# A change to a kernel

A Trainium2 kernel in Tile for eight cores. Each change is traced through the code before it is run; then its result is given, and at the end why.

## The inputs

From the reference program:

~~~python
D_MODEL = 1024
BATCH = 1
SEQ = 512
DEPTH = 2
HEAD_DIM = 64
SB_HEADS = 8
SB_WIDTH = SB_HEADS * HEAD_DIM
CONV_CH = 512
CONV_WIDTH = 3
ATT_HEADS = 16
KV_HEADS = 4
GQA_REP = ATT_HEADS // KV_HEADS
ATT_WIDTH = ATT_HEADS * HEAD_DIM
KV_WIDTH = KV_HEADS * HEAD_DIM
IDX_HEADS = 8
IDX_DIM = 64
TOPK_MAX = 256
REL_BUCKETS = 32
REL_MAX_DIST = 128
FFN_HIDDEN = ((-(-8 * D_MODEL // 3) + 255) // 256) * 256
QBLOCK = 128
EPS = 1e-6
N_EVEN = (DEPTH + 1) // 2
N_ODD = DEPTH // 2
EVEN_IN = 3 * SB_WIDTH + 3 * CONV_CH
ODD_IN = ATT_WIDTH + 2 * KV_WIDTH + IDX_HEADS * IDX_DIM + IDX_DIM + IDX_HEADS
kernel_name = "hybrid_stickbreak_shortconv_dsa_block"
_drawn_inputs = setup_float32
def setup_float32(seed: int = 0) -> dict:
    key = jax.random.key(0)
    ks = jax.random.split(key, 14)
    f32 = jnp.float32
    nrm = lambda k, shape, fan_in: jax.random.normal(k, shape, f32) * fan_in ** -0.5
    return {
        'x': jax.random.normal(ks[0], (BATCH, SEQ, D_MODEL), f32),
        'norm_mix': 1.0 + 0.01 * jax.random.normal(ks[1], (DEPTH, D_MODEL), f32),
        'norm_ffn': 1.0 + 0.01 * jax.random.normal(ks[2], (DEPTH, D_MODEL), f32),
        'ev_w_in': nrm(ks[3], (N_EVEN, D_MODEL, EVEN_IN), D_MODEL),
        'ev_conv_w': nrm(ks[4], (N_EVEN, CONV_WIDTH, CONV_CH), CONV_WIDTH),
        'ev_w_out': nrm(ks[5], (N_EVEN, SB_WIDTH + CONV_CH, D_MODEL), SB_WIDTH + CONV_CH),
        'od_w_in': nrm(ks[6], (N_ODD, D_MODEL, ODD_IN), D_MODEL),
        'od_q_gain': 1.0 + 0.01 * jax.random.normal(ks[7], (N_ODD, HEAD_DIM), f32),
        'od_k_gain': 1.0 + 0.01 * jax.random.normal(ks[8], (N_ODD, HEAD_DIM), f32),
        'od_w_out': nrm(ks[9], (N_ODD, ATT_WIDTH, D_MODEL), ATT_WIDTH),
        'rel_bias': 0.5 * jax.random.normal(ks[10], (REL_BUCKETS, ATT_HEADS), f32),
        'ffn_w_gate': nrm(ks[11], (DEPTH, D_MODEL, FFN_HIDDEN), D_MODEL),
        'ffn_w_up': nrm(ks[12], (DEPTH, D_MODEL, FFN_HIDDEN), D_MODEL),
        'ffn_w_down': nrm(ks[13], (DEPTH, FFN_HIDDEN, D_MODEL), FFN_HIDDEN),
    }
def setup_float32(seed=0):
    import zlib
    import numpy as np
    out = dict(_drawn_inputs(seed))
    spreads = {}
    factors = {'norm_mix': 3.191,
     'norm_ffn': 12.887,
     'od_q_gain': 48.44,
     'od_k_gain': 54.881,
     'rel_bias': 8.0}
    for name, (base, spread) in spreads.items():
        noise = np.random.default_rng([zlib.crc32(name.encode()), seed]).standard_normal(out[name].shape)
        drawn = base * np.exp(spread * noise) if base else spread * noise
        out[name] = __import__('jax').numpy.asarray(drawn.astype(out[name].dtype))
    for name, factor in factors.items():
        out[name] = (out[name] * factor).astype(out[name].dtype)
    return out
def setup_inputs():
    return {k: jnp.asarray(v).astype(jnp.bfloat16) for k, v in setup_float32(0).items()}
~~~

## The kernel

This version passes the check below. Parts that the changes do not touch are left out, as marked.

~~~python
import math
import numpy as np
import ml_dtypes
from contextlib import ExitStack
import concourse.bass as bass
from concourse import mybir
AF = mybir.ActivationFunctionType
ALU = mybir.AluOpType
AX = mybir.AxisListType
BF = mybir.dt.bfloat16
F16 = mybir.dt.float16
F32 = mybir.dt.float32
G = [list(range(8))]
CORE = ("core_a", "core_b", "hbm")
NEG = -1.0e30
EPS = 1e-6
ROUNDS = 7
HEADS = [(gp * 8 + r, gp * 8 + 4 + r) for gp in range(2) for r in range(4)]
LNEXP = "natural_log_exp_and_others"
def input_shard_spec():
    return {
        "ev_conv_w": (None, None, CORE),
        "ffn_w_gate": (None, None, CORE),
        "ffn_w_up": (None, None, CORE),
        "ffn_w_down": (None, CORE, None),
    }
def _bucket_of(dist):
    d = np.maximum(dist, 1).astype(np.float32)
    large = 16 + (np.log(d / np.float32(16)) / np.float32(math.log(8.0)) * np.float32(16)).astype(np.int32)
    large = np.minimum(large, 31)
    return np.where(dist < 16, dist, large)
# ... lines 32 to 34 left out
    block = ((i[:, None] // 64) == (i[None, :] // 64))
    ones = np.ones((128, 128))
    anti = ((i[:, None] // 16) == (i[None, :] // 16)) * ((i[:, None] % 16) + (i[None, :] % 16) == 15)
    pairT = np.zeros((128, 128))
    pairT[:64] = same[:64]
    tri = -8.0 * (i[:, None] >= i[None, :])
    cmask = np.where(i[:, None] < i[None, :], 0.0, NEG)
    pairn = same * np.where(i[None, :] < 64, 1.0, -1.0)
    sel = np.zeros((128, 2, 4, 8, 16))
    for c in range(4):
        for f in range(16):
            for h in range(2):
                sel[64 * h + 16 * c + f, h, c, :, f] = NEG
    carry = (i[:, None] < 64) * (i[None, :] == i[:, None] + 64)
    cols = [tri, -8.0 * ones, cmask, ones, block, anti, pairT, same, pairn, sel.reshape(128, 1024), carry]
    return np.concatenate(cols, 1).astype(ml_dtypes.bfloat16)
def _constsf():
    i = np.arange(128)
    same = ((i[:, None] % 64) == (i[None, :] % 64)).astype(float)
    lo = np.repeat(np.where(i >= 64, -1.0, 0.0)[:, None], 128, 1)
    half = (i // 64)[:, None]
    off = np.zeros((128, ROUNDS + 1, 2))
    st = np.zeros((128, ROUNDS))
    for r in range(ROUNDS):
        st[:, r] = 1.01 * 5.0 ** -(r + 1)
        off[:, r, 0] = (1 + 2 * half[:, 0]) * st[:, r]
        off[:, r, 1] = (2 + 2 * half[:, 0]) * st[:, r]
    dif = off[:, 1:] - off[:, :-1, 0:1]
    dif[:, -1, 1] = dif[:, -1, 0] + st[:, -1]
    return np.concatenate([same, lo, off[:, 0] - 0.005, dif.reshape(128, -1), st], 1).astype(np.float32)
def kernel(tc, ins, outs):
    nc = tc.nc
    out = outs[0]
    x = ins["x"]
    ident_d = nc.inline_tensor(np.eye(128).astype(ml_dtypes.bfloat16), name="ident_c")
    cst_d = nc.inline_tensor(_consts(), name="cst")
    cstf_d = nc.inline_tensor(_constsf(), name="cstf")
    q_i = np.arange(512)
    causal_d = nc.inline_tensor(np.where(q_i[None, :] <= q_i[:, None], 0.0, NEG).astype(ml_dtypes.bfloat16), name="causal")
    onehot = np.zeros((32, 512), np.float32)
    onehot[_bucket_of(511 - q_i), q_i] = 1.0
    onehot_d = nc.inline_tensor(onehot.astype(ml_dtypes.bfloat16), name="onehot")
    es = ExitStack()
    with es:
        W = es.enter_context(tc.sbuf_pool(name="w", bufs=1))
        A = es.enter_context(tc.sbuf_pool(name="a", bufs=1))
        P = es.enter_context(tc.psum_pool(name="p", bufs=1))
        D = es.enter_context(tc.tile_pool(name="d", bufs=1, space=bass.MemoryType.DRAM))
        pid = nc.sync.partition_id()
        def ps(tag, shape=None, dt=F32):
            return P.tile(shape or [128, 512], dt, name="ps_" + tag, tag=tag)
        def sb(name, shape, dt=BF, tag=None):
            return A.tile(shape, dt, name=name, tag=tag or name)
        def fit(name, tag, cap, shape, dt=BF):
            t = A.tile([128, cap], dt, name=name, tag=tag)
            n = math.prod(shape[1:])
            ap = t[0:shape[0], 0:n]
            if len(shape) == 3:
                ap = ap.rearrange("p (a b) -> p a b", a=shape[1])
            elif len(shape) == 4:
                ap = ap.rearrange("p (a b c) -> p a b c", a=shape[1], b=shape[2])
            return ap
        pin = tc.keep_in_program_order
        def pin_pool():
            sends = [i for i in nc.cur_bb.bb.instructions if "RemoteDMA" in type(i).__name__]
            if len(sends) > 1:
                tc.add_manual_dep(sends[-1], sends[-2].name,
                                  mybir.DependencyInfo(mybir.DependencyClass.NoSync, mybir.DependencyReason.DATA), reason="send order")
        def coll(o, i, **kw):
            with tc.collective(replica_groups=G, shared_outs=[o], sems=1) as cc:
                inc = cc.remote_dma_broadcast_einops(o, i, remote_sem=cc.sems[0], **kw)
                cc.wait_inc(cc.sems[0], inc, acquire=[o])
        tc.keep_in_program_order(nc.scalar.preload_act_table_set(LNEXP))
        xn = [fit(f"xn{i}", f"og{i}", 1024, [128, 1024]) for i in range(4)]
        ident_t = W.tile([128, 128], BF, name="ident")
        nc.gpsimd.dma_start(out=ident_t[:], in_=ident_d[:, :])
        ident = ident_t[:]
        gsrc = W.tile([32, 128], BF, name="gsrc")
        nc.scalar.dma_start(out=gsrc[0:16, :], in_=ins["norm_mix"].rearrange("l (k p) -> (l k) p", p=128))
        nc.scalar.dma_start(out=gsrc[16:32, :], in_=ins["norm_ffn"].rearrange("l (k p) -> (l k) p", p=128))
        for t in range(4):
            nc.sync.dma_start(out=xn[t][:], in_=x[0, t * 128:(t + 1) * 128, :])
        w0 = W.tile([128, 4096], BF, name="w0", tag="bias")[:, 0:3072].rearrange("p (k s c) -> p k s c", k=8, s=6)
        win = ins["ev_w_in"]
        for slot, sec in ((0, 0), (1, 3), (2, 1), (3, 4), (4, 2), (5, 5)):
            nc.sync.dma_start(
                out=w0[:, :, slot, :],
                in_=win[0, :, bass.ds(pid * 64 + sec * 512, 64)].rearrange("(k p) c -> p k c", p=128))
        C = W.tile([128, 2304], BF, name="C")
        nc.sync.dma_start(out=C[:, 0:384], in_=cst_d[:, 0:384])
        tri, m8, cmask, ones, block, anti, pairT, same, pairn = (C[:, 128 * k:128 * (k + 1)] for k in range(9))
        carry = C[:, 2176:2304]
        sel = C[:, 1152:2176].rearrange("p (h c m) -> p h c m", h=2, c=4)
        cw = W.tile([128, 3], BF, name="cw")
        xo = A.tile([128, 1024], BF, name="xo", tag="qs")[0:64]
        for c in range(4):
            nc.sync.dma_start(out=xo[16 * c:16 * c + 16, :], in_=x[0, bass.ds(pid * 16 + 128 * c, 16), :])
        nc.sync.dma_start(out=C[:, 384:1152], in_=cst_d[:, 384:1152])
        wo0 = W.tile([128, 8, 1024], BF, name="wo0", tag="wo")
        for hf in range(2):
            for q4 in range(4):
                nc.sync.dma_start(out=wo0[hf * 64:(hf + 1) * 64, 2 * q4:2 * q4 + 2, :],
                                  in_=ins["ev_w_out"][0, hf * 512 + q4 * 128:hf * 512 + (q4 + 1) * 128, :].rearrange("(c p) n -> p c n", p=64))
        wg = W.tile([128, 8, 384], BF, name="wg")
        wu = W.tile([128, 8, 384], BF, name="wu")
        wd = W.tile([128, 3, 1024], BF, name="wd")
        nc.gpsimd.memset(wg[:, :, 352:384], 0.0)
        nc.gpsimd.memset(wu[:, :, 352:384], 0.0)
        nc.gpsimd.memset(wd[96:128, 2, :], 0.0)
        def load_up(l, ks=range(4)):
            for k in ks:
                for t_, nm in ((wg, "ffn_w_gate"), (wu, "ffn_w_up")):
                    nc.sync.dma_start(out=t_[:, 2 * k:2 * k + 2, 0:352], in_=ins[nm][l, k * 256:(k + 1) * 256, :].rearrange("(k p) c -> p k c", p=128))
        def load_down(l):
            for k in range(2):
                nc.sync.dma_start(out=wd[:, k, :], in_=ins["ffn_w_down"][l, k * 128:(k + 1) * 128, :])
            nc.sync.dma_start(out=wd[0:96, 2, :], in_=ins["ffn_w_down"][l, 256:352, :])
        cm = W.tile([64, 512], BF, name="cm")
        for c in range(4):
            nc.sync.dma_start(out=cm[16 * c:16 * c + 16, :], in_=causal_d[bass.ds(pid * 16 + 128 * c, 16), :])
        load_up(0, (0, 1))
        cstf = W.tile([128, 258 + 3 * ROUNDS], F32, name="cstf")
        qkg = W.tile([128, 2], BF, name="qkg")
        rb = W.tile([32, 16], BF, name="rb")
        oh = W.tile([32, 512], BF, name="oh")
        nc.gpsimd.dma_start(out=cw[64:128, :], in_=ins["ev_conv_w"][0].rearrange("t c -> c t"))
        nc.gpsimd.dma_start(out=rb[:], in_=ins["rel_bias"][:, :])
        nc.gpsimd.dma_start(out=oh[:], in_=onehot_d[:, :])
        for hf in range(2):
            nc.gpsimd.dma_start(out=qkg[hf * 64:(hf + 1) * 64, 0:1], in_=ins["od_q_gain"].rearrange("o d -> d o"))
            nc.gpsimd.dma_start(out=qkg[hf * 64:(hf + 1) * 64, 1:2], in_=ins["od_k_gain"].rearrange("o d -> d o"))
        w1v = ins["od_w_in"][0].rearrange("(k p) c -> p k c", p=128)
        w1 = W.tile([128, 8, 2120], BF, name="w1")
        wid = W.tile([128, 8, 2, 64], BF, name="wid")
        gate_d = D.tile([8, 64], BF, name="gate_d")
        def after(n, ap, keep=lambda i: i):
            g = keep(nc.sync.dma_start(out=gate_d[n:n + 1, 0:ap.shape[1]], in_=ap))
            return tc.issue_after(g.ins)
        epsb = W.tile([128, 1], F32, name="epsb")
        nc.vector.memset(epsb[:], EPS)
        warm = W.tile([128, 512], BF, name="warm")
        nc.vector.memset(warm[:], 0.0)
        def warmup(n, lhsT=None, rhs=None, tag="t1"):
            pw_ = ps(tag)
            for _ in range(n):
                nc.tensor.matmul(pw_[:] if lhsT is None else pw_[0:lhsT.shape[1], :], lhsT if lhsT is not None else warm[:, 0:128], rhs if rhs is not None else warm[:], start=True, stop=True)
        mm = lambda *a, **k: pin(nc.tensor.matmul(*a, **k))
        act = lambda *a, **k: pin(nc.scalar.activation(*a, **k))
        dve = nc.vector
        ss = A.tile([128, 4], F32, name="ss")
        lnv = A.tile([128, 4], F32, name="lnv")
        rs = A.tile([128, 4], F32, name="rs")
        ptb = [[ps("z%d" % (2 * h + k), [128, 4, 256], BF) for k in range(2)] for h in range(2)]
        xTh = [A.tile([128, 8, 256], BF, name=f"xT{h}", tag=("xT", "xTb")[h]) for h in range(2)]
        pw0 = ps("t1")
        def square(t, eng):
            junk = sb("junk%d" % (t % 2), [128, 1024], BF, tag=("hl", "hr")[t % 2])
            if eng == 0:
                act(junk[:], xn[t][:], AF.Square, accum_out=ss[:, t:t + 1])
            else:
                pin(dve.scalar_tensor_tensor(out=junk[:], in0=xn[t][:], scalar=1.0, in1=xn[t][:],
                                             op0=ALU.mult, op1=ALU.mult, accum_out=ss[:, t:t + 1]))
        def fill0(n):
            for _ in range(n):
                mm(pw0[:], warm[:, 0:128], warm[:], start=True, stop=True)
        def turn_x(t):
            h, o = divmod(t, 2)
            for kt in range(8):
                pin(nc.tensor.transpose(ptb[h][kt // 4][:, kt % 4, o * 128:(o + 1) * 128], xn[t][:, kt * 128:(kt + 1) * 128], ident))
        def copy_x(h, kt, eng):
            src, g = ptb[h][kt // 4][:, kt % 4, :], gT[:, kt:kt + 1]
            if eng == 0:
                act(xTh[h][:, kt, :], src, AF.Copy, scale=g)
            else:
                pin(dve.tensor_scalar_mul(xTh[h][:, kt, :], src, g))
        fill0(6)
        gps = ps("t0", [128, 32], BF)
        turn_x(0)
        pin(nc.tensor.transpose(gps[:], gsrc[:], ident[0:32, 0:32]))
        gT = W.tile([128, 32], F32, name="gT")
        turn_x(1)
        turn_x(2)
        turn_x(3)
        rhi = A.tile([128, 4], BF, name="rhi")
        rlo = A.tile([128, 4], BF, name="rlo")
        R = sb("R", [128, 512], F32, tag="x1")
        half = lambda h: slice(256 * h, 256 * h + 256)
        def row_scale(h):
            c_ = slice(2 * h, 2 * h + 2)
            act(lnv[:, c_], ss[:, c_], AF.Ln, bias=epsb[:], scale=1.0 / 1024)
            act(rs[:, c_], lnv[:, c_], AF.Exp, scale=-0.5)
        def split_scale(h):
            c_ = slice(2 * h, 2 * h + 2)
            pin(dve.tensor_copy(rhi[:, c_], rs[:, c_]))
            pin(dve.tensor_tensor(out=rlo[:, c_], in0=rs[:, c_], in1=rhi[:, c_], op=ALU.subtract))
        def spread_scale(h):
            pR = ps("z0", [128, 256])
            for t in range(2):
                for k, r_ in enumerate((rhi, rlo)):
                    mm(pR[:, t * 128:(t + 1) * 128], r_[:, 2 * h + t:2 * h + t + 1].to_broadcast([128, 128]), ident, start=k == 0, stop=k == 1)
            return pR
        kts = (4, 5, 6, 7, 0, 1, 2, 3)
        def proj(pp, slots, h, part=slice(0, 8)):
            for kt in kts[part]:
                mm(pp, w0[:, kt, slots, :], xTh[h][:, kt, :], start=kt == kts[0], stop=kt == kts[-1])
        square(0, 0)
        act(gT[:], gps[:], AF.Copy)
        square(1, 1)
        for kt in range(8):
            copy_x(0, kt, 0 if kt < 4 else 1)
        row_scale(0)
        square(2, 0)
        for kt in (4, 5, 6, 7):
            copy_x(1, kt, 1)
        split_scale(0)
        for kt in (0, 1, 2, 3):
            copy_x(1, kt, 1)
        pO = ps("t1", [64, 512])
        mm(pO[:], warm[:, 0:64], warm[:], start=True, stop=False, skip_group_check=True)
        pA0 = ps("b0", [128, 256])
        proj(pA0[:], slice(0, 2), 0)
        pR = spread_scale(0)
        square(3, 0)
        row_scale(1)
        act(R[:, half(0)], pR[:], AF.Copy)
        pA1 = ps("z3", [128, 256])
        proj(pA1[:], slice(0, 2), 1, slice(0, 4))
        pB0 = ps("b1", [128, 256])
        proj(pB0[:], slice(2, 4), 0)
        proj(pA1[:], slice(0, 2), 1, slice(4, 8))
        AT = A.tile([128, 512], BF, name="AT")
        BT = A.tile([128, 512], BF, name="BT")
        CV = A.tile([128, 512], BF, name="CV", tag="catR")
        gg = A.tile([128, 512], BF, name="gg")
        yy = fit("yy", "fsum0", 512, [128, 512], F32)
        cwf = A.tile([128, 3], F32, name="cwf")
        h_ = slice(64, 128)
        def scaled(dst, src, h):
            pin(dve.tensor_tensor(out=dst[:, half(h)], in0=src[:], in1=R[:, half(h)], op=ALU.mult))
        def gate(h):
            pin(dve.tensor_tensor(out=gg[h_, half(h)], in0=BT[h_, half(h)], in1=CV[h_, half(h)], op=ALU.mult))
        def conv0(h):
            if h:
                act(yy[h_, half(h)], gg[h_, half(h)], AF.Copy, scale=cwf[h_, 2:3])
            else:
                pin(dve.tensor_scalar_mul(yy[h_, half(h)], gg[h_, half(h)], cwf[h_, 2:3]))
        def conv(h, eng):
            a, b = 256 * h, 256 * h + 256
            for k in (1, 2):
                a_ = max(a, k)
                pin(dve.scalar_tensor_tensor(out=yy[h_, a_:b], in0=gg[h_, a_ - k:b - k], scalar=cwf[h_, 2 - k:3 - k], in1=yy[h_, a_:b], op0=ALU.mult, op1=ALU.add))
            pin(eng.tensor_tensor(out=cat4[h_, 2 * h:2 * h + 2], in0=own(AT[h_])[:, 2 * h:2 * h + 2], in1=own(yy[h_])[:, 2 * h:2 * h + 2], op=ALU.mult))
        cat = A.tile([128, 512], BF, name="cat")
        own = lambda ap: ap.rearrange("p (c s f) -> p c s f", c=4, s=8)
        cat4 = cat[:].rearrange("p (s c f) -> p c s f", s=8, c=4)
        split_scale(1)
        scaled(AT, pA0, 0)
        scaled(BT, pB0, 0)
        pR = spread_scale(1)
        pB1 = ps("z2", [128, 256])
        proj(pB1[:], slice(2, 4), 1)
        pC0 = ps("t0", [128, 256])
        proj(pC0[:], slice(4, 6), 0, slice(0, 4))
        act(R[:, half(1)], pR[:], AF.Copy)
        pin(nc.scalar.preload_act_table(AF.Softplus))
        scaled(AT, pA1, 1)
        scaled(BT, pB1, 1)
        zt, spt = [], []
        for b in range(4):
            n = 512 - 128 * b
            z = ps("z%d" % b, [128, n])
            mm(z[:], BT[0:64, b * 128:(b + 1) * 128], AT[0:64, b * 128:512], start=True, stop=False, skip_group_check=True)
            mm(z[:, 0:128], ident, cmask, start=False, stop=True, skip_group_check=True)
            s_ = sb("sp%d" % b, [128, n], F16)
            act(s_[:], z[:], AF.Softplus, scale=0.125)
            zt.append(z)
            spt.append(s_)
        pin(nc.scalar.preload_act_table_set(LNEXP))
        pin(dve.tensor_copy(cwf[h_], cw[h_]))
        later = {1: sb("later1", [128, 128], F16), 0: sb("later0", [128, 256], F16)}
        pin(dve.tensor_tensor(out=later[1][:], in0=spt[2][:, 128:256], in1=spt[3][:], op=ALU.add))
        pin(dve.tensor_tensor(out=later[0][:, 0:128], in0=spt[1][:, 128:256], in1=spt[2][:, 0:128], op=ALU.add))
        pin(dve.tensor_tensor(out=later[0][:, 128:256], in0=spt[1][:, 256:384], in1=later[1][:], op=ALU.add))
        proj(pC0[:], slice(4, 6), 0, slice(4, 8))
        scaled(CV, pC0, 0)
        gate(0)
        conv0(0)
        pC1 = ps("b1", [128, 256])
        proj(pC1[:], slice(4, 6), 1)
        scaled(CV, pC1, 1)
        gate(1)
        wts = {}
        for b in (3, 2, 1, 0):
            if b == 0:
                pV = ps("b0", [128, 4, 64], BF)
                for t in range(4):
                    pin(nc.tensor.transpose(pV[:, t, :], CV[0:64, t * 128:(t + 1) * 128], ident[0:64, 0:64]))
                vS0 = A.tile([128, 4, 64], BF, name="vS0")
                act(vS0[:], pV[:], AF.Copy)
            z = zt[b]
            mm(z[:], tri, spt[b][:], start=False, stop=b == 3, skip_group_check=True)
            if b < 3:
                mm(z[:, 128:256], m8, spt[b + 1][:, 0:128], start=False, stop=b == 2, skip_group_check=True)
            if b < 2:
                mm(z[:, 256:], m8, later[b][:], start=False, stop=True, skip_group_check=True)
            wts[b] = sb("wt%d" % b, [128, 512 - 128 * b], BF)
            act(wts[b][:], z[:], AF.Exp, scale=0.125)
# ... lines 342 to 345 left out
        for b in (3, 2, 1, 0):
            mm(pO[:, b * 128:512], vS0[:, b, :], wts[b][:], start=False, stop=b == 0, skip_group_check=True)
        pw1 = ps("z3")
        for _ in range(3):
            mm(pw1[:], warm[:, 0:128], warm[:], start=True, stop=True)
        act(cat4[0:64], own(pO[:]), AF.Copy)
        pxo = ps("t0", [128, 8, 64], BF)
        for kt in range(8):
            pin(nc.tensor.transpose(pxo[:, kt, :], xo[:, kt * 128:(kt + 1) * 128], ident[0:64, 0:64]))
        xoT = A.tile([128, 8, 64], BF, name="xoT")
        pin(dve.tensor_copy(xoT[:], pxo[:]))
        ebf = W.tile([16, 1024], BF, name="ebf")
        eps_ = ps("t1", [16, 512])
        mm(eps_[:], rb[:], oh[:], start=True, stop=True)
        nc.gpsimd.memset(ebf[:, 512:1024], NEG)
        ed = D.tile([16, 1024], BF, name="ed")
# ... lines 362 to 364 left out
        catR = A.tile([128, 8, 64], BF, name="catR")
        coll(catR[:], cat[:].rearrange("p (s f) -> p s f", s=8), rearrange="R p S f -> S p R f")
        warmup(1, lhsT=cat[:, 0:128], tag="z1")
        def count(rows):
            return len(range(64)[rows])
        class Norm:
            def __init__(self, gcol, name):
                self.gcol, self.name = gcol, name
                self.pn = ps("t1", [128, 64])
                self.xg = sb("xg", [128, 8, 64], F32)
                self.sq = sb("sq", [128, 8, 64], BF)
            def feed(self, xt, kts=(0, 8), rows=slice(0, 64), mm=True, gain=True):
                (a, b) = kts
                pin(nc.scalar.activation(self.sq[:, a:b, rows], xt[:, a:b, rows], AF.Square))
                if mm:
                    self.sums(kts, rows)
                if gain:
                    self.gain(xt, kts, rows)
            def gain(self, xt, kts=(0, 8), rows=slice(0, 64), eng=None, to=None):
                (a, b) = kts
                pin((eng or nc.vector).tensor_tensor(out=(self.xg if to is None else to)[:, a:b, rows], in0=xt[:, a:b, rows],
                                            in1=gT[:, self.gcol + a:self.gcol + b].unsqueeze(2).to_broadcast([128, b - a, rows.stop - rows.start]), op=ALU.mult))
            def sums(self, kts, rows):
                for kt in range(*kts):
                    self.last = nc.tensor.matmul(self.pn[:, rows], ones, self.sq[:, kt, rows], start=kt == 0, stop=kt == 7, skip_group_check=True)
                    pin(self.last)
            def rstd(self, parts=(slice(0, 64),), k=0):
                if k == 0:
                    self.l = sb("nl", [128, 64], F32)
                    self.r = sb("nr", [128, 64], F32)
                rows = parts[k]
                nc.scalar.activation(self.l[:, rows], self.pn[:, rows], AF.Ln, bias=epsb[:], scale=1.0 / 1024)
                return nc.scalar.activation(self.r[:, rows], self.l[:, rows], AF.Exp, scale=-0.5)
            def apply(self, h, kts=(0, 8), rows=slice(0, 64)):
                (a, b) = kts
                return nc.vector.tensor_tensor(out=h, in0=self.xg[:, a:b, rows],
                                        in1=self.r[:, rows].unsqueeze(1).to_broadcast([128, b - a, count(rows)]), op=ALU.mult)
        def out_proj(w_, a_, tags, xres, xout, gcol, name, parts, RC, l):
            spans = ((0, 4), (4, 7), (7, 8))
            def stages(hs, send, spread_r):
                nm = Norm(gcol, name)
                first = [i for i, r in enumerate(RC) if parts[0].start <= r.start < parts[0].stop]
                def project(k, j):
                    a, b = spans[j]
                    po = ps(tags[k][j], [128, b - a, 32])
                    for ct in range(a, b):
                        for c in range(8):
                            pin(nc.tensor.matmul(po[:, ct - a, :], w_()[:, c, ct * 128:(ct + 1) * 128], a_(k, c), start=c == 0, stop=c == 7))
                    return po
                def residual(k, j, po):
                    a, b = spans[j]
                    pin(nc.vector.tensor_tensor(out=xout[:, a:b, parts[k]], in0=po[:], in1=xres[:, a:b, parts[k]], op=ALU.add))
                    nm.feed(xout, kts=spans[j], rows=parts[k], gain=False, mm=False)
                def raw(a, b):
                    pin(nc.vector.tensor_tensor(out=hs[0][:, a:b, :], in0=xout[:, a:b, RC[0]],
                                                in1=gT[:, gcol + a:gcol + b].unsqueeze(2).to_broadcast([128, b - a, count(RC[0])]), op=ALU.mult))
# ... lines 421 to 440 left out
                def late():
# ... lines 442 to 449 left out
                    if l == 0:
                        with after(1, hs[-1][0:1, 0, 0:12]):
                            nc.sync.dma_start(out=cstf[:], in_=cstf_d[:, :])
                            for k in range(4):
                                nc.sync.dma_start(out=w1[:, 2 * k:2 * k + 2, 1536:2120], in_=w1v[:, 2 * k:2 * k + 2, 1536:2120])
                            nc.sync.dma_start(out=ed[:], in_=ebf[:])
                return late
            return stages
        x1 = A.tile([128, 8, 64], F32, name="x1")
        def ffn(RC, l, stages, more, back, steps, sems, outs_):
            NR = len(RC)
# ... lines 461 to 463 left out
            rall = A.tile([128, 8, n0], F32, name=f"rall{l}")
            with tc.collective(replica_groups=G, shared_outs=[t[:] for t in halls] + outs_ + [rall[:]], sems=NR + sems + 2) as cc:
                def spread_r(r):
                    inc = cc.remote_dma_broadcast_einops(rall[:], r, remote_sem=cc.sems[NR + sems], repeat="R p f -> S p R f")
                    pin_pool()
                    cc.wait_inc(cc.sems[NR + sems], inc, acquire=[rall[:]])
                def send(i, k=None):
                    to, src = (halls[i], hs[i]) if i else (halls[0][:, k], hs[0][:, 4 * k:4 * k + 4, :])
                    sem = cc.sems[NR + sems + 1 if k else i]
                    inc = cc.remote_dma_broadcast_einops(to, src.rearrange("p k f -> p (k f)"), remote_sem=sem, repeat="R p f -> S p R f")
                    pin_pool()
                    cc.wait_inc(sem, inc, acquire=[to])
                late = stages(hs, send, spread_r)
                hds = {}
                def front(i):
                    n = count(RC[i])
                    pg = ps(("b0", "z0")[i % 2], [128, 3, 8 * n])
                    pu = ps(("b1", "z1")[i % 2], [128, 3, 8 * n])
                    for m in range(3):
# ... lines 483 to 523 left out
        x2 = A.tile([128, 8, 64], F32, name="x2")
        RC0 = (slice(0, 12), slice(12, 32), slice(32, 52), slice(52, 64))
        NR = len(RC0)
        xb = A.tile([128, 8, 64], BF, name="xb", tag="x3b")
        recs = [fit(f"rec0_{i}", f"rec{i}", 1280, [128, 8, 8 * count(r)]) for i, r in enumerate(RC0)]
        nm1 = []
        def more0(cc, halls):
            pass
        bias = W.tile([128, 4096], BF, name="bias", tag="bias")[:].rearrange("p (k c) -> p k c", k=8)
        def back0(cc, i, hd):
            n = count(RC0[i])
            part = fit(f"part0_{i}", f"part{i}", 1280, [128, 8, 8, n])
            down(lambda c, d, pd: (part[:, :, c:d, :], pd[:].rearrange("p c (s f) -> p s c f", s=8)), hd, n,
                 ("b0", "b1", "z0", "z3") if i == NR - 1 else ("z2", "z3"))
            if i != 2:
                with after((2, 4, 0, 5)[i], part[0:1, 0, 7 if i else 0, 0:12]):
                    if i == 0:
                        for k in range(4):
                            nc.sync.dma_start(out=w1[:, 2 * k:2 * k + 2, 1024:1536], in_=w1v[:, 2 * k:2 * k + 2, 1024:1536])
                    for k in ((0, 1), (2, 3, 4, 5), (), (6, 7))[i]:
                        nc.sync.dma_start(out=w1[:, k, 0:1024], in_=w1v[:, k, 0:1024])
            inc = cc.remote_dma_broadcast_einops(recs[i][:], part[:].rearrange("p s c f -> p s (c f)"), remote_sem=cc.sems[NR + i], rearrange="R p S f -> S p R f")
            cc.wait_inc(cc.sems[NR + i], inc, acquire=[recs[i][:]])
# ... lines 547 to 552 left out
        def total0(cc, i):
# ... lines 554 to 566 left out
            if i != 2:
                rows = slice(RC0[2].start, 64) if i == 3 else rows
                nm1[0].gain(x2, rows=rows, to=xb)
                nm1[0].gain(x2, rows=rows, eng=nc.gpsimd)
        def sums0(cc, i):
            nm1[0].sums((0, 8), slice(RC0[1].start, RC0[3].start) if i == 1 else RC0[i])
        halves = (slice(0, 32), slice(32, 64))
        ffn(RC0, 0, out_proj(lambda: wo0, lambda k, c: catR[:, c, halves[k]], (("b0", "b1", "z0"), ("z1", "z2", "z3")), xoT, x1, 16, "h0", halves, RC0, 0),
            more0, back0,
            [("front", 0), ("front", 1), ("back", 0), ("front", 2), ("back", 1), (total0, 0), ("front", 3), (sums0, 0), ("back", 2), ("back", 3),
# ... lines 577 to 580 left out
        h1 = A.tile([128, 8, 64], BF, name="h1")
        qi = A.tile([128, 4, 128], BF, name="qi")
        qb = A.tile([128, 8, 128], BF, name="qb")
        nc.gpsimd.memset(qi[:], 0.0)
        nc.gpsimd.memset(qb[:], 0.0)
        gq = W.tile([128, 2], F32, name="gq")
        kiT = A.tile([128, 64], BF, name="kiT")
        kiA = A.tile([128, 8, 64], BF, name="kiA")
        kA = fit("kA", "xT", 4096, [128, 8, 128])
        vD = D.tile([8, 64, 256], BF, name="vD")
        vS = A.tile([128, 4, 256], BF, name="vS")
        kn = A.tile([128, 128], BF, name="kn")
        kc = A.tile([128, 128], F32, name="kc")
        vO = A.tile([64, 256], BF, name="vO")
        wsel = A.tile([128, 4], F32, name="wsel")
        dwt = A.tile([128, 4, 128], BF, name="dwt")
        dwn = A.tile([128, 4, 128], BF, name="dwn")
# ... lines 598 to 601 left out
        rmx = A.tile([128, 2], F32, name="rmx")
        thr = A.tile([128, ROUNDS, 2], F32, name="thr")
        rg = A.tile([128, 1], F32, name="rg")
        offs = A.tile([128, ROUNDS * 3], F32, name="offs")
        base = A.tile([128, 2], F32, name="base")
        klim = A.tile([128, 2], F32, name="klim")
        nc.gpsimd.memset(klim[:, 0:1], 384.0)
        nc.gpsimd.memset(klim[:, 1:2], 256.0)
        pre = A.tile([128, ROUNDS, 2], F32, name="pre")
        cnt = A.tile([128, ROUNDS, 2], F32, name="cnt")
        cnd = A.tile([128, ROUNDS, 2], BF, name="cnd")
        at = A.tile([128, 2, 8, 32], BF, name="at")
        nmx = A.tile([128, 8], F32, name="nmx")
        mm = lambda *a, **k: pin(nc.tensor.matmul(*a, **k))
        act = lambda *a, **k: pin(nc.scalar.activation(*a, **k))
        dve = nc.vector
        def dummies(n, tag):
            pw_ = ps(tag) if isinstance(tag, str) else tag
            for _ in range(n):
                mm(pw_[:], warm[:, 0:128], warm[:], start=True, stop=True)
        with tc.collective(replica_groups=G, shared_outs=[kiA[:], kA[:], vD[:]], sems=3) as cc:
            pk = ps("z0", [128, 64])
# ... lines 624 to 630 left out
            r2 = A.tile([128, 2], F32, name="r2")
# ... lines 632 to 636 left out
            with after(3, kiA[0:1, 0, 0:16]):
                nc.sync.dma_start(out=C[:, 1152:2304], in_=cst_d[:, 1152:2304])
                wo1 = W.tile([128, 8, 1024], BF, name="wo1", tag="wo")
                for h2 in range(2):
                    if h2:
                        for gp in range(2):
                            for h in range(8):
                                ew = bass.AP(ed[:].tensor, (gp * 8 + h) * 1024, [[1, 16], [128, 4], [1, 624]])
                                nc.sync.dma_start(out=bias[16 * h:16 * h + 16, 4 * gp:4 * gp + 4, :], in_=ew[:, :, bass.ds(112 - pid * 16, 512)])
                    for q4 in range(2):
                        r0 = HEADS[4 * q4][h2] * 64
                        for q2 in range(2):
                            nc.sync.dma_start(out=wo1[h2 * 64:(h2 + 1) * 64, 4 * q4 + 2 * q2:4 * q4 + 2 * q2 + 2, :],
                                              in_=ins["od_w_out"][0, r0 + q2 * 128:r0 + (q2 + 1) * 128, :].rearrange("(c p) n -> p c n", p=64))
            for h2 in range(2):
# ... lines 652 to 659 left out
            for h2 in range(2):
                s = slice(64 * h2, 64 * h2 + 64)
                pin(dve.tensor_scalar(out=wsel[s, :], in0=pwv[s, :, h2], scalar1=r2[s, 1:2], scalar2=sc_, op0=ALU.mult, op1=ALU.mult))
            for k in range(2):
                for s in (slice(0, 64), slice(64, 128)):
                    act(qi[s, 2 * k:2 * k + 2, s], pqi[k][s], AF.Copy)
            for hp in range(4):
                pin(dve.tensor_scalar_mul(dwn[:, hp, :], pairn, wsel[:, hp:hp + 1]))
                pin(nc.gpsimd.tensor_scalar(out=dwt[:, hp, :], in0=same, scalar1=wsel[:, hp:hp + 1], scalar2=None, op0=ALU.mult))
            for hf in range(2):
                pin(nm.apply(h1[:, 4 * hf:4 * hf + 4, :], kts=(4 * hf, 4 * hf + 4)))
            psn, psc = ps("t1", [128, 512]), ps("b1", [128, 512])
            sca = fit("sca", "xTb", 2048, [128, 1024])[:].bitcast(F32)
            pq = ps("b0", [128, 512])
            groups = [(j, h2) for j in range(8) for h2 in range(2)]
            def q_proj(n):
                for _ in range(min(n, len(groups))):
                    j, h2 = groups.pop(0)
                    c0 = HEADS[j][h2] * 64
                    for kt in range(8):
                        mm(pq[h2 * 64:h2 * 64 + 64, j * 64:(j + 1) * 64], w1[:, kt, c0:c0 + 64], h1[:, kt, :], start=kt == 0, stop=kt == 7)
# ... lines 681 to 690 left out
            def score(p_, w_, hp, first=False):
                return mm(p_[:], w_[:, hp, :], rls[hp][:], start=first, stop=hp == 3, skip_group_check=True)
            for hp in range(4):
                score(psn, dwn, hp, hp == 0)
            mm(psc[:], pairT[0:64, :], cm[:], start=True, stop=False, skip_group_check=True)
            pin(dve.reduce_max(out=rmx[:, 0:1], in_=psn[:], axis=AX.X))
            pin(dve.tensor_scalar_mul(rmx[:, 1:2], rmx[:, 0:1], cstf[:, 128:129]))
            for hp in range(4):
                score(psc, dwt, hp)
            act(sca, psc[:], AF.Copy)
            prg = ps("t1", [128, 2])
            mm(prg[:], cstf[:, 0:128], rmx[:], start=True, stop=True)
            pin(dve.tensor_copy(rg[:], prg[:, 0:1]))
# ... lines 704 to 713 left out
            def bias_mm(c, gps_, tag):
                w = 128 * (c + 1)
                pl = lgp[c] = ps(tag, [128, len(gps_), w])
                flat = pl[:].rearrange("p a b -> p (a b)")
                if len(gps_) > 1:
                    mm(flat, warm[:, 0:128], warm[:, 0:2 * w], start=True, stop=False, skip_group_check=True)
                for k, gp in enumerate(gps_):
                    lg[c, gp] = pl[:, k, :]
                    mm(lg[c, gp], anti, bias[:, 4 * gp + 3 - c, 0:w], start=len(gps_) == 1, stop=False, skip_group_check=True)
            def qk_mm(c, gps_):
                for gp in gps_:
                    mm(lg[c, gp], qb[:, 4 * gp + c, :], kA[:, :, gp * 64:(gp + 1) * 64].rearrange("p r (c f) -> p c r f", c=4)[:, 0:c + 1],
                       start=False, stop=c == 0, skip_group_check=True)
            def mask_mm(c, gps_, m, last):
                w = 128 * (c + 1)
                for gp in gps_:
                    mm(lg[c, gp][:, 0:min(w, 256)], sel[:, 1, c, :], m[:, 0:min(w, 256)], start=False, stop=last, skip_group_check=True)
                    if w > 256:
                        mm(lg[c, gp][:, 256:w], sel[:, 0, c, :], m[:, 0:w - 256], start=False, stop=last, skip_group_check=True)
            psk = []
            def cut_scores(h):
                if h == 0:
                    psk.append(ps("t0", [128, 256]))
                s, c_ = slice(64 * h, 64 * h + 64), slice(256 - 256 * h, 512 - 256 * h)
                mm(psk[0][s, :], pairT[0:64, s], cm[:, c_], start=True, stop=False, skip_group_check=True)
                for hp in range(4):
                    mm(psk[0][s, :], dwt[:, hp, s], rls[hp][:, c_], start=False, stop=hp == 3, skip_group_check=True)
            jd = sb("jd", [128, 512], BF, tag="AT")
            ja = sb("ja", [128, 512], BF, tag="BT")
            stp = lambda r: offs[:, 2 * ROUNDS + r:1 + 2 * ROUNDS + r]
            pnn = ps("t1", [128, ROUNDS])
            for r in range(ROUNDS):
                act(ja[:], psc[:], AF.Sign, scale=-1.0, bias=thr[:, r, 1:2], accum_out=cnt[:, r, 1:2])
                pin(dve.tensor_scalar(out=jd[:], in0=sca, scalar1=thr[:, r, 0:1], scalar2=None, op0=ALU.is_lt, op1=ALU.add, accum_out=cnt[:, r, 0:1]))
                pin(dve.tensor_tensor(out=cnd[:, r, :], in0=cnt[:, r, :], in1=klim[:], op=ALU.is_le))
                mm(pnn[:, r:r + 1], same, cnd[:, r, 0:1], start=True, stop=False, skip_group_check=True)
                mm(pnn[:, r:r + 1], same, cnd[:, r, 1:2], start=False, stop=True, skip_group_check=True)
                pin(dve.tensor_scalar_add(pre[:, r, :], offs[:, 2 * r:2 + 2 * r], thr[:, r, 0:1]))
                if r + 1 < ROUNDS:
# ... lines 753 to 782 left out
                elif r == 4:
                    act(hr[:], hl[:], AF.Exp, scale=-0.5)
                    act(qs[:, 256:512], pq[:, 256:512], AF.Copy)
                    for gp in range(2):
                        for h2 in range(2):
                            s = slice(h2 * 64, h2 * 64 + 64)
                            v4 = lambda ap: ap[s, gp * 256:(gp + 1) * 256].rearrange("p (r c f) -> p c r f", r=4, c=4)
                            pin(nc.gpsimd.tensor_tensor(out=qb[s, gp * 4:gp * 4 + 4, s].rearrange("p c (r f) -> p c r f", r=4), in0=v4(qs), in1=v4(hr), op=ALU.mult))
                    cut_scores(1)
                    dummies(1, "z0")
                elif r == 5:
# ... lines 794 to 797 left out
                    for q in range(8):
                        vload = nc.sync.dma_start(out=vS[16 * q:16 * q + 16, :, :], in_=vD[q].rearrange("(c f) n -> f c n", c=4))
                    bias_mm(3, (0,), "z0")
                    bias_mm(2, (0,), "z2")
                    bias_mm(3, (1,), "z1")
                    bias_mm(2, (1,), "b0")
            pin(dve.scalar_tensor_tensor(out=base[:], in0=pnn[:, ROUNDS - 1:ROUNDS].to_broadcast([128, 2]), scalar=stp(ROUNDS - 1), in1=pre[:, ROUNDS - 1, :], op0=ALU.mult, op1=ALU.add))
        with tc.issue_after(vload.ins):
# ... lines 806 to 817 left out
        cts = A.tile([128, 2], F32, name="cts")
        ctb = A.tile([128, 2], BF, name="ctb")
        room = A.tile([128, 1], F32, name="room")
        prm = ps("t1", [128, 1])
        pin(dve.tensor_scalar(out=ul[:], in0=psk[:], scalar1=lo_, scalar2=None, op0=ALU.is_lt, op1=ALU.add, accum_out=cts[:, 0:1]))
        pin(dve.scalar_tensor_tensor(out=ee[:], in0=psk[:], scalar=hi_, in1=ul[:], op0=ALU.is_lt, op1=ALU.subtract, accum_out=cts[:, 1:2]))
        act(ctb[:], cts[:], AF.Copy)
        mask_mm(3, (0, 1), ul, False)
        mask_mm(2, (0,), ul, False)
        mm(prm[:], same, ctb[:, 0:1], start=True, stop=False, skip_group_check=True)
        mm(prm[:], carry, ctb[:, 1:2], start=False, stop=True, skip_group_check=True)
        mask_mm(2, (1,), ul, False)
        pin(dve.tensor_tensor_scan(out=cu[:, ::-1], data0=ee[:, ::-1], data1=warm[:, 0:256], initial=0.0, op0=ALU.add, op1=ALU.add))
        pin(dve.tensor_scalar(out=room[:], in0=prm[:], scalar1=-1.0, scalar2=384.0, op0=ALU.mult, op1=ALU.add))
        pin(dve.scalar_tensor_tensor(out=vv[:], in0=cu[:], scalar=room[:], in1=ee[:], op0=ALU.is_le, op1=ALU.mult))
# ... lines 833 to 837 left out
        def r_max(c):
            if c < 2:
                pair = lgp[c][:]
                pin(dve.tensor_reduce(out=nmx[:, 2 * c:2 * c + 2], in_=pair, op=ALU.max, axis=AX.X, negate=True))
            else:
                for gp in range(2):
                    q = 2 * c + gp
                    pin(dve.reduce_max(out=nmx[:, q:q + 1], in_=lg[c, gp], axis=AX.X, negate=True))
        def expo(c, gp):
            q, w = 2 * c + gp, 128 * (c + 1)
            prs[q] = fit(f"pr{q}", ("part", "rec")[gp] + str(c), 1280, [128, w])
            act(prs[q], lg[c, gp], AF.Exp, bias=nmx[:, q:q + 1])
        units = [[(3, 0)], [(3, 1)], [(2, 0)], [(2, 1)], [(1, 0), (1, 1)], [(0, 0), (0, 1)]]
        def turn(u, tag):
            n = units[u][0][0] + 1
            pts[u] = ps(tag, [128, len(units[u]) * n, 128], BF)
            for j, (c, gp) in enumerate(units[u]):
                for kt in range(n):
                    pin(nc.tensor.transpose(pts[u][:, j * n + kt, :], prs[2 * c + gp][:, kt * 128:(kt + 1) * 128], ident))
        def spread(u):
            n = len(units[u]) * (units[u][0][0] + 1)
            prT[u] = A.tile([128, n, 128], BF, name=f"prT{u}", tag="prT%d" % (u % 4))
            pin(dve.tensor_copy(prT[u][:], pts[u][:]))
        def apply_v(u):
            for j, (c, gp) in enumerate(units[u]):
                n = c + 1
                for h2 in range(2):
                    s = slice(h2 * 64, h2 * 64 + 64)
                    g = 2 * gp + h2
                    for d in range(2):
                        dst = (low[:, d] if c < 2 else pat[d])[s, gp, :, 16 * (c % 2):16 * (c % 2) + 16]
                        for kt in range(n):
                            mm(dst, ones[:, 0:64] if d else vS[:, kt, g * 64:(g + 1) * 64], prT[u][:, j * n + kt, s],
                               start=kt == 0, stop=kt == n - 1, skip_group_check=True)
        lden = fit("lden", "hl", 512, [128, 2, 8, 32], F32)
        rden = fit("rden", "hr", 512, [128, 2, 8, 32], F32)
        def inverse(k, sums):
            act(lden[:, k], sums.rearrange("p a b c -> p (a b) c"), AF.Ln)
            act(rden[:, k], lden[:, k], AF.Exp, scale=-1.0)
        def settle(k, vals):
            pin(dve.tensor_tensor(out=at[:, k], in0=vals.rearrange("p a b c -> p (a b) c"), in1=rden[:, k], op=ALU.mult))
# ... lines 879 to 888 left out
        expo(2, 1)
        turn(0, "t1")
        spread(0)
        pat[1] = ps("z0", [128, 2, 4, 32])
# ... lines 893 to 899 left out
        spread(2)
        turn(3, "t1")
        r_max(0)
        expo(0, 0)
# ... lines 904 to 912 left out
        spread(5)
        low = ps("b0", [128, 2, 2, 4, 32])
        apply_v(4)
        settle(0, pat[0][:])
# ... lines 917 to 919 left out
        x3b = A.tile([128, 8, 64], BF, name="x3b", tag="x3b")
        x3r = A.tile([128, 8, 64], BF, name="x3r")
        RC1 = (slice(48, 64), slice(32, 48), slice(16, 32), slice(0, 16, 2), slice(1, 16, 2))
        NR1 = len(RC1)
        recf = [fit(f"recf{i}", f"rec{i}", 1280, [128, 8, 8 * count(r)]) for i, r in enumerate(RC1)]
        outg = [fit(f"outg{i}", f"og{i}", 1024, [8 * count(r), 8, 128]) for i, r in enumerate(RC1)]
        x3 = A.tile([128, 8, 64], F32, name="x3", tag="x1")
        def more1(cc, halls):
            pin(nc.vector.tensor_copy(x3b[:], x3[:]))
            inc = cc.remote_dma_broadcast_einops(x3r[:], x3b[:], remote_sem=cc.sems[3 * NR1], rearrange="R p S f -> S p R f")
            pin_pool()
            cc.wait_inc(cc.sems[3 * NR1], inc, acquire=[x3r[:]])
        def back1(cc, i, hd):
            n = count(RC1[i])
            part = fit(f"part1_{i}", f"part{i}", 1280, [128, 8, 8 * n])
            if i in (1, 2):
                for q in ((2,), (3, 4))[i - 1]:
                    x3c[q] = A.tile([128, 8 * count(RC1[q])], BF, name=f"x3c{q}")
                    pin(nc.vector.tensor_copy(x3c[q][:].rearrange("p (r f) -> p r f", r=8), x3r[:, :, RC1[q]]))
            down(lambda c, d, pd: (part[:, c:d, :], pd[:]), hd, n,
                 ("z2", "z0", "z1", "b0") if i == NR1 - 1 else ("z3", "z2"), act_only=i in (1, 2, 3))
            inc = cc.remote_dma_broadcast_einops(recf[i][:], part[:], remote_sem=cc.sems[NR1 + i], rearrange="R p S f -> S p R f")
            cc.wait_inc(cc.sems[NR1 + i], inc, acquire=[recf[i][:]])
            pin_pool()
        tots, x3c = {}, {}
        def total1(cc, i):
            n = count(RC1[i])
            fs = A.tile([128, 8 * n], F32, name=f"fsm{i}")
            tots[i] = A.tile([128, 8 * n], BF, name=f"tot{i}")
            pin(nc.vector.tensor_reduce(out=fs[:], in_=recf[i][:].rearrange("p s f -> p f s"), op=ALU.add, axis=AX.X))
            pin(nc.vector.tensor_tensor(out=tots[i][:].rearrange("p (r f) -> p r f", r=8), in0=fs[:].rearrange("p (r f) -> p r f", r=8), in1=x3r[:, :, RC1[i]], op=ALU.add))
        def fin1(cc, i):
            n = count(RC1[i])
            pf = ps(("t0", "t1")[i % 2], [8 * n, 128])
            if i in tots:
                pin(nc.tensor.matmul(pf[:], tots[i][:], ident, start=True, stop=True))
# ... lines 956 to 959 left out
            fo = A.tile([8 * n, 128], BF, name=f"fo{i}")
# ... lines 961 to 968 left out
            dst = out[0, 128 * c:128 * c + 128, :].rearrange("(p g) n -> g p n", g=step)[RC1[i].start % 16]
            pin((nc.scalar if i == 3 else nc.sync).dma_start(out=dst, in_=outg[i][:].rearrange("p s c -> p (s c)")))
        ffn(RC1, 1, out_proj(lambda: wo1, lambda k, c: at[:, k, c, :], (("z1", "z3", "t0"), ("z2", "b1", "z0")), x2, x3, 24, "h2", halves[::-1], RC1, 1),
            more1, back1,
            [("front", 0), ("front", 1), ("back", 0), (total1, 0), ("front", 2), ("back", 1), (fin1, 0), ("front", 3), ("back", 2), (total1, 1), ("front", 4), (fin1, 1), ("back", 3),
# ... lines 974 to 976 left out
~~~

## The check

Each version is built for the chip and then run in the instruction-level simulator with its race detector on. The run must end, and the outputs must be finite and agree with the reference within bounds. A version can fail by a data race, a semaphore race, a deadlock, NaN or inf, wrong values, a read of memory that it has not written, or a refusal by the build. The simulator fills memory that was never written with NaN and refuses most reads of bytes that still belong to an earlier tile. Tile gives a tile its slot at its first write; tiles of one tag take their slots in the order in which the code first writes them, while other ready work may be reordered; a deadlock over slots is found when the kernel is built. The race detector takes semaphore waits and drains, with what follows from them, as order. Queue order serves between TensorE's matmuls and transposes, except in the row-tile case below; on another engine it does not order a compute instruction's write after an earlier compute instruction's read, whatever the distance. It also counts as data races, when nothing orders them, two engines on one PSUM bank and 32-partition quadrant, reads included; two matmuls from different row tiles of one tiling mode into one bank and quadrant; and two Pool instructions in which different Q7 cores both read or both write the same 16 partitions, the cores being counted from each operand's start partition. A wait on an engine's compute instruction covers its earlier compute instructions. Most reads of SBUF or PSUM bytes last written under another tensor's name are refused, padding included.

## Change 1, to the kernel above

~~~diff
--- before.py
+++ after.py
@@ -112,11 +112,15 @@
         gsrc = W.tile([32, 128], BF, name="gsrc")
         nc.scalar.dma_start(out=gsrc[0:16, :], in_=ins["norm_mix"].rearrange("l (k p) -> (l k) p", p=128))
         nc.scalar.dma_start(out=gsrc[16:32, :], in_=ins["norm_ffn"].rearrange("l (k p) -> (l k) p", p=128))
-        for t in range(4):
-            nc.sync.dma_start(out=xn[t][:], in_=x[0, t * 128:(t + 1) * 128, :])
+        load_x = lambda t: nc.sync.dma_start(out=xn[t][:], in_=x[0, t * 128:(t + 1) * 128, :])
+        load_x(0)
+        load_x(1)
         w0 = W.tile([128, 4096], BF, name="w0", tag="bias")[:, 0:3072].rearrange("p (k s c) -> p k s c", k=8, s=6)
         win = ins["ev_w_in"]
         for slot, sec in ((0, 0), (1, 3), (2, 1), (3, 4), (4, 2), (5, 5)):
+            if slot == 2:
+                load_x(2)
+                load_x(3)
             nc.sync.dma_start(
                 out=w0[:, :, slot, :],
                 in_=win[0, :, bass.ds(pid * 64 + sec * 512, 64)].rearrange("(k p) c -> p k c", p=128))
@@ -214,7 +218,6 @@
         gT = W.tile([128, 32], F32, name="gT")
         turn_x(1)
         turn_x(2)
-        turn_x(3)
         rhi = A.tile([128, 4], BF, name="rhi")
         rlo = A.tile([128, 4], BF, name="rlo")
         R = sb("R", [128, 512], F32, tag="x1")
@@ -243,16 +246,17 @@
         for kt in range(8):
             copy_x(0, kt, 0 if kt < 4 else 1)
         row_scale(0)
+        pO = ps("t1", [64, 512])
+        mm(pO[:], warm[:, 0:64], warm[:], start=True, stop=False, skip_group_check=True)
+        pA0 = ps("b0", [128, 256])
+        proj(pA0[:], slice(0, 2), 0)
+        turn_x(3)
         square(2, 0)
         for kt in (4, 5, 6, 7):
             copy_x(1, kt, 1)
         split_scale(0)
         for kt in (0, 1, 2, 3):
             copy_x(1, kt, 1)
-        pO = ps("t1", [64, 512])
-        mm(pO[:], warm[:, 0:64], warm[:], start=True, stop=False, skip_group_check=True)
-        pA0 = ps("b0", [128, 256])
-        proj(pA0[:], slice(0, 2), 0)
         pR = spread_scale(0)
         square(3, 0)
         row_scale(1)
~~~

### Trace

1. The hunks in order.
 - Hunk 1: the four x loads on the sync queue become `load_x(t)`. Loads 0 and 1 go first, and loads 2 and 3 go inside the `w0` loop at `slot == 2`. Buffers: `xn[0..3]` (tags og0..og3) and `w0` (tag bias).
 - Hunk 2: `turn_x(3)` leaves its place after `turn_x(2)`.
 - Hunk 3: `pO` (tag t1), its seed matmul, `pA0` (b0) and `proj(pA0...)` move ahead of `square(2, 0)`. `turn_x(3)` (z2, z3) follows them, then the xTh[1] copies and `split_scale(0)`.

2. Loads. The loop's slot values are 0, 1, 2, 3, 4, 5. At the first trip (0) and second (1) only w0 pieces are sent. At the third (2) `load_x(2)` and `load_x(3)` run once, then slot 2's piece. At the last trip (5) only the piece goes. Every tile of `xn` is therefore written exactly once, with rows 0:128, 128:256, 256:384 and 384:512. The lambda's `xn`, `x` and `nc` all exist above its line. All readers of `xn[2]` and `xn[3]` (`turn_x`, `square`) come later in the code, so the tracked write-before-read dependency yields a wait on the DMA. Queue position is not relied upon.

3. Names at the new position. `proj` needs `kts`, `w0` and `xTh`, and `ps` and `mm` are needed too. `kts` and `def proj` stand before `square(0, 0)`, and the moved block comes after `row_scale(0)`. `pO` and `pA0` are next used in later lines (`scaled(AT, pA0, 0)`, the `pO` accumulation), so each is bound in time.

4. Does `proj(pA0)` read xTh[0] before it is written? It reads `xTh[0][:, kt, :]` for kt 4,5,6,7,0,1,2,3. The loop `copy_x(0, kt, 0 if kt < 4 else 1)` for all eight kt stays above: ACT writes 0..3, DVE writes 4..7. Their source is ptb[0] (z0, z1), filled by `turn_x(0)` and `turn_x(1)`, both still earlier. `gT` is written by `act(gT[:], gps[:], AF.Copy)`, also earlier. The weights read are slots 0 and 1, 128 columns, loaded before x 2 and 3.

5. Does anything read ptb[1] before `turn_x(3)`? With h=1, o=1, it writes `ptb[1][kt // 4][:, kt % 4, 128:256]` in z2 and z3. The readers are `copy_x(1, kt, 1)` for kt 4..7 and 0..3, and both loops lie below the new call. In the interval PE writes t1 and b0, ACT reads t0 (the gT copy), and ACT and DVE read z0 and z1. The banks are distinct, so no collision pair arises on z2 or z3.

6. Half of each bank is filled by `turn_x(2)`, and the other half arrives after nine unrelated matmuls. Can it be damaged? The Trainium skill's PSUM page says a 2-byte transpose clears the bank's bits, never accumulates, and leaves other bytes' data. Each run is 128 bf16, even and starting on a 256-byte boundary, so each element lands at its address. `turn_x(2)`'s columns 0:128 survive, and the bits play no part because the bank is not accumulated into under that tile.

7. Bank t1. `pw0` is written only by `fill0(6)`, ahead of `turn_x(0)`. `pO` takes the slot afterwards, as before. Between the new and old places of `pO` stand `turn_x(3)`, `square(2, 0)`, the copies and `split_scale(0)`, and none uses t1 or b0. The zero seed, `start=True, stop=False`, keeps its role until the `start=False` matmuls. t1 sees no other tile in the printed lines between.

8. A wait cycle? PE order becomes: fills, turn 0, gsrc, turn 1, turn 2, seed, eight pA0 matmuls, turn 3, `spread_scale(0)`. The pA0 matmuls wait for the xTh[0] copies. ACT's pinned items before those are `square(0, 0)` and the gT copy; DVE's is `square(1, 1)`. None depends on `turn_x(3)`. Then `pR` takes z0 once xTh[0]'s copies have read it, and `pA1` takes z3 after `copy_x(1, 4..7)`, which wait for turn 3, already issued. `spread_scale(0)` needs `split_scale(0)`, which on DVE follows copies of kt 4..7 that need turns 2 and 3. All edges point forward.

9. The junk tiles keep their order: hl for squares 0 and 2, hr for 1 and 3. `square(2, 0)` reads `xn[2]` only. Shapes, operands and pool sizes are unchanged, so there is no space sum to form.

10. The omitted lines (back0, down, ffn, fin1 and others) lie outside this region and are not relied on. No fault was found. The riskiest new access is `turn_x(3)` writing z2/z3 late, closed by its standing ahead of both `copy_x(1, ...)` loops and by the transpose leaving the neighbouring data. The arithmetic is identical to the earlier version. The forecast is that the version passes.

Verdict before the run: it passes the check (chance of passing: 96 in 100).

### Result

The version passed the check.

## Why change 1 passed

A near version read memory that it had not written, or went out of bounds:

~~~text
concourse.bass_interp.WorkerFailure: Worker process crashed during simulation: 1 (exit code 1), 2 (exit code 1), 3 (exit code 1), 4 (exit code 1), 5 (exit code 1), 6 (exit code 1), 7 (exit code 1), 8 (exit code 1)
Worker 1 raised RuntimeError: Attempt to read data for psum tensor ps_z3_185 (id: 4) accessed memory that's partially uninitialized
(The other workers' errors are in this exception's `raised`, and on stderr.)
~~~

From that version to this one:

~~~diff
--- before.py
+++ after.py
@@ -247,4 +247,9 @@
             copy_x(0, kt, 0 if kt < 4 else 1)
         row_scale(0)
+        pO = ps("t1", [64, 512])
+        mm(pO[:], warm[:, 0:64], warm[:], start=True, stop=False, skip_group_check=True)
+        pA0 = ps("b0", [128, 256])
+        proj(pA0[:], slice(0, 2), 0)
+        turn_x(3)
         square(2, 0)
         for kt in (4, 5, 6, 7):
@@ -253,9 +258,4 @@
         for kt in (0, 1, 2, 3):
             copy_x(1, kt, 1)
-        pO = ps("t1", [64, 512])
-        mm(pO[:], warm[:, 0:64], warm[:], start=True, stop=False, skip_group_check=True)
-        pA0 = ps("b0", [128, 256])
-        proj(pA0[:], slice(0, 2), 0)
-        turn_x(3)
         pR = spread_scale(0)
         square(3, 0)
~~~

The risk is that `turn_x(3)` leaves its place beside `turn_x(2)`. It fills columns 128:256 of each 256-column slice of `ptb[1]` (z2, z3), while `copy_x(1, kt, ...)` reads whole slices, `ptb[h][kt // 4][:, kt % 4, :]`. The new call stands after `proj(pA0[:], slice(0, 2), 0)` and before both `copy_x(1, kt, 1)` loops, so every copy has all its bytes written earlier in the code, and the tracked dependency makes it wait.

In the near version the call stood below those loops. The first copies are kt 4..7, on `ptb[1][1]`, tag z3; only `turn_x(2)` had filled columns 0:128. The message says psum tensor `ps_z3_185` was "partially uninitialized". It does not name the reader, likely the kt 4 copy. The deciding rule, from the code and the stated check: Tile orders a read only after writes that precede it in the code, and most reads of unwritten memory are refused.

The moved projection is sound too: it reads `xTh[0]`, whose copies stay above it, and slots 0 and 1 of `w0`, whose loads stand earlier in the code, and writes b0. By the Trainium skill's PSUM page, a 2-byte transpose overwrites, and aligned even runs land at their own addresses, so the later half leaves `turn_x(2)`'s half intact. The chip was not run.

The trace in hindsight. The forecast was right. Step 5 decided it: both `copy_x(1, ...)` loops lie below the new call, which is exactly what the near version broke. Step 6 closed the half-filled bank; its nine matmuls are one seed plus eight. Step 8 has one false count: "ACT's pinned items before those are `square(0, 0)` and the gT copy". The code also pins `preload_act_table_set(LNEXP)`, so there are three; it does not depend on `turn_x(3)`, and the conclusion stands. The pass settles that the build found no slot cycle in the new PE order, and that in the simulator the delayed x loads are waited for. No step rested on left-out lines.

To carry over. When one of several writers that together fill a PSUM tile is moved, find the first reader of any of the bytes that it writes and check that the moved writer still precedes it in the code.
